# A change to a kernel

A Trainium2 kernel in raw Bass. Each change is traced through the code before it is run; then its result is given, and at the end why.

## The inputs

From the reference program:

~~~python
D_MODEL = 1024
BATCH = 1
SEQ = 512
DEPTH = 2
N_A_LAYERS = DEPTH // 2
N_B_LAYERS = DEPTH - N_A_LAYERS
D_FF = 2816
RMS_EPS = 1e-6
RWKV_HEAD_DIM = 64
RWKV_HEADS = D_MODEL // RWKV_HEAD_DIM
D_DECAY_LORA = 64
D_AAA_LORA = 64
D_MV_LORA = 32
D_GATE_LORA = 64
GN_EPS = 64e-5
DIL_GROUPS = ((128, 1), (512, 4), (2048, 16))
N_GROUPS = len(DIL_GROUPS)
ATTN_HEAD_DIM = 64
ATTN_HEADS = D_MODEL // ATTN_HEAD_DIM
Q_WIDTH = N_GROUPS * ATTN_HEADS * ATTN_HEAD_DIM
NEG_INF = -1e30
kernel_name = "rwkv7_yoco_dilated_macaron"
_drawn_inputs = setup_inputs
def setup_inputs(seed: int = 0) -> dict:
    key = jax.random.key(seed)
    ks = iter(jax.random.split(key, 40))
    f32 = jnp.float32
    D, F, NA, NB = D_MODEL, D_FF, N_A_LAYERS, N_B_LAYERS
    H, N = RWKV_HEADS, RWKV_HEAD_DIM
    def nrm(shape, scale):
        return jax.random.normal(next(ks), shape, f32) * scale
    def gain(shape):
        return 1.0 + nrm(shape, 0.02)
    def unif(shape, lo, hi):
        return jax.random.uniform(next(ks), shape, f32, lo, hi)
    return {
        "x": nrm((BATCH, SEQ, D), 1.0),
        "ffn_norm": gain((DEPTH, 2, D)),
        "ffn_w_in": nrm((DEPTH, 2, D, 2 * F), D ** -0.5),
        "ffn_w_out": nrm((DEPTH, 2, F, D), F ** -0.5),
        "mix_norm": gain((DEPTH, D)),
        "rwkv_mu": unif((NA, 6, D), 0.0, 1.0),
        "rwkv_w_rkv": nrm((NA, 3, D, D), D ** -0.5),
        "rwkv_w0": unif((NA, D), -5.0, -1.0),
        "rwkv_w1": nrm((NA, D, D_DECAY_LORA), D ** -0.5),
        "rwkv_w2": nrm((NA, D_DECAY_LORA, D), 0.1 * D_DECAY_LORA ** -0.5),
        "rwkv_a0": nrm((NA, D), 0.1),
        "rwkv_a1": nrm((NA, D, D_AAA_LORA), D ** -0.5),
        "rwkv_a2": nrm((NA, D_AAA_LORA, D), 0.5 * D_AAA_LORA ** -0.5),
        "rwkv_v0": 1.0 + nrm((NA - 1, D), 0.1),
        "rwkv_v1": nrm((NA - 1, D, D_MV_LORA), D ** -0.5),
        "rwkv_v2": nrm((NA - 1, D_MV_LORA, D), 0.5 * D_MV_LORA ** -0.5),
        "rwkv_g1": nrm((NA, D, D_GATE_LORA), D ** -0.5),
        "rwkv_g2": nrm((NA, D_GATE_LORA, D), D_GATE_LORA ** -0.5),
        "rwkv_k_k": 0.85 + nrm((NA, D), 0.05),
        "rwkv_k_a": 1.0 + nrm((NA, D), 0.05),
        "rwkv_r_k": nrm((NA, H, N), 0.1),
        "rwkv_ln_w": gain((NA, D)),
        "rwkv_ln_b": nrm((NA, D), 0.02),
        "rwkv_w_o": nrm((NA, D, D), D ** -0.5),
        "kv_norm": gain((D,)),
        "w_kv": nrm((D, 2 * Q_WIDTH), D ** -0.5),
        "k_norm": gain((N_GROUPS, ATTN_HEAD_DIM)),
        "attn_w_q": nrm((NB, D, Q_WIDTH), D ** -0.5),
        "q_norm": gain((NB, N_GROUPS, ATTN_HEAD_DIM)),
        "attn_w_o": nrm((NB, ATTN_HEADS * ATTN_HEAD_DIM, D), (ATTN_HEADS * ATTN_HEAD_DIM) ** -0.5),
    }
def setup_inputs(seed=0):
    import zlib
    import numpy as np
    out = dict(_drawn_inputs(seed))
    spreads = {}
    factors = {'ffn_norm': 3.323,
     'mix_norm': 2.884,
     'rwkv_w1': 8.0,
     'rwkv_w2': 8.0,
     'rwkv_k_k': 3.06,
     'rwkv_ln_w': 5.329,
     'rwkv_ln_b': 5.223,
     'kv_norm': 8.0,
     'k_norm': 8.0,
     'q_norm': 8.0}
    for name, (base, spread) in spreads.items():
        noise = np.random.default_rng([zlib.crc32(name.encode()), seed]).standard_normal(out[name].shape)
        drawn = base * np.exp(spread * noise) if base else spread * noise
        out[name] = __import__('jax').numpy.asarray(drawn.astype(out[name].dtype))
    for name, factor in factors.items():
        out[name] = (out[name] * factor).astype(out[name].dtype)
    return out
~~~

## The kernel

This version passes the check below. Parts that the changes do not touch are left out, as marked.

~~~python
from contextlib import ExitStack
import numpy as np
import concourse.bass as bass
from concourse import mybir
F32 = mybir.dt.float32
F32R = mybir.dt.float32r
ALU = mybir.AluOpType
ACT = mybir.ActivationFunctionType
AX = mybir.AxisListType
BF16 = mybir.dt.bfloat16
NEG = -1e30
P = 128
SLOTS = 4
# ... lines 14 to 25 stand in the diff
    _, T, D = x_in.shape
    KT = D // P
    FF = a["ffn_w_out"].shape[2]
    FT = FF // P
    TB = T // P
# ... lines 31 to 36 left out
    with ctx:
# ... lines 38 to 42 left out
        bank = [ctx.enter_context(nc.psum_tensor(f"bank{i}", [P, 512], F32)) for i in range(8)]
        def tensors(stack, **shapes):
            return [stack.enter_context(nc.sbuf_tensor(n, [P, *sh], dt)) for n, (sh, dt) in shapes.items()]
        CH, HD = 64, 64
        NC, UNITS = T // CH, 2 * TB
        x, w_hi, ident, ones, par, stat = tensors(
            ctx, x=((KT, T), F32), w_hi=((SLOTS, CHUNK), F32R), ident=((P,), F32), ones=((P,), F32),
            par=((232,), F32), stat=((4, 16), F32))
        with ExitStack() as c:
            am, inv_x, inv_g = tensors(c, am=((2, UNITS, 4 * P), F32), inv_x=((2, 4, P), F32), inv_g=((2, 4, P), F32))
# ... lines 53 to 55 left out
        with ExitStack() as c:
            xg_hi, xg_lo, hid_hi, hid_lo, gate, up = tensors(
                c, xg_hi=((KT, T), F32R), xg_lo=((KT, T), F32R), hid_hi=((FT, T), F32R), hid_lo=((FT, T), F32R),
                gate=((2, T), F32), up=((2, T), F32))
        with ExitStack() as c:
            x_rows, par_rows = tensors(c, x_rows=((TB, D), F32), par_rows=((2, P), F32))
        with ExitStack() as c:
            with ExitStack() as c1:
                h, mixed, mix_hi, mix_lo, lora1 = tensors(
                    c1, h=((KT, T + 1), F32), mixed=((4, T), F32), mix_hi=((4, T), F32R), mix_lo=((4, T), F32R),
# ... lines 66 to 78 stand in the diff
            k_all, r_all, v_all, lora_u, lora2 = tensors(
                c, k_all=((KT, T), F32), r_all=((KT, T), F32), v_all=((TB, D), F32), lora_u=((3, T), F32),
                lora2=((2, D), F32))
        NG = a["k_norm"].shape[0]
        HEADS = D // HD
        with ExitStack() as c:
# ... lines 85 to 91 left out
            _, q_all = tensors(c, xg_again=((2 * KT, T), F32), q_all=((KT, NG, T), F32))
# ... lines 93 to 122 left out
        for i, (name, _) in enumerate(vectors):
            PAR[name] = i * KT
        ROWS_A = P // KT
        def col(name, k):
            return par[:, PAR[name] + k:PAR[name] + k + 1]
        PAR_QK = len(vectors) * KT
# ... lines 129 to 144 left out
        work_done = sem("work_done")
        work_read = [sem(f"work_read{i}") for i in range(2)]
        EVENTS = dict(
            undecay=1, decay=1, kkr=1, sq=1, scan_p=NC, scan_r=NC, floor=1, inv=1, spread_pre=1, tk=1, kp=1, kka=1, bt=1,
            kt=1, ar=4, pend=1, rk=1, firstm=2, first=2, t=10, x=10, g=10, gs=10, u=10, us=10, z=NC, zs=NC, sa=NC, sas=NC,
            st=NC - 1, decayed=NC - 2, state=NC - 1, y=NC, ys=1, ysq=1, ginv=1, groot=1, spread_post=1, yl=1, biased=1,
            y_hi=1, y_lo=1)
# ... lines 152 to 159 left out
        w_landed = [[sem(f"w_landed{i}_{h}") for h in range(2)] for i in range(SLOTS)]
# ... lines 161 to 187 left out
        keys_landed = [[sem(f"keys_landed{i}_{g}") for g in range(3)] for i in range(2)]
        values_landed = [[sem(f"values_landed{i}_{g}") for g in range(3)] for i in range(2)]
# ... lines 190 to 202 left out
        def load_chunk(sp, c, halves, i=None, step=0):
            s = c % SLOTS
            if i is not None or c >= SLOTS:
                sp.wait_ge(w_lo_ready, plus(c - SLOTS + 1, i, step))
# ... lines 207 to 214 left out
        def split_hi(act, c, i=None, step=0):
            s = c % SLOTS
            for h in range(2):
                act.wait_ge(w_landed[s][h], plus((c // SLOTS + 1) * 16, i, step * 16 // SLOTS))
            if i is not None or c >= SLOTS:
                act.wait_ge(w_used, plus(c - SLOTS + 1, i, step))
            act.activation(w_hi[:, s, :], w_raw[:, s, :], ACT.Copy).then_inc(w_hi_ready, 1)
        def split_lo(pool, c, i=None, step=0):
            s = c % SLOTS
            pool.wait_ge(w_hi_ready, plus(c + 1, i, step))
            pool.tensor_tensor(w_lo[:, s, :], w_raw[:, s, :], w_hi[:, s, :].bitcast(F32),
                               ALU.subtract).then_inc(w_lo_ready, 1)
# ... lines 227 to 252 left out
        def update_dve(dve, ph):
# ... lines 254 to 263 left out
                dve.scalar_tensor_tensor(x[:, m], bank[m][:, :], ph["scale"], x[:, m],
                                         ALU.mult, ALU.add).then_inc(x_new, 1)
            def low(m):
                dve.wait_ge(xg_hi_ready, KT * p + m + 1)
                dve.scalar_tensor_tensor(xg_lo[:, m], x[:, m], col(ph["gain"], m), xg_hi[:, m].bitcast(F32),
                                         ALU.mult, ALU.subtract).then_inc(xg_lo_ready, 1)
# ... lines 270 to 288 left out
        def update_act(act, ph):
# ... lines 290 to 292 left out
            for m in range(KT):
                act.wait_ge(x_new, KT * u + m + 1)
                if p is not None:
                    act.activation(xg_hi[:, m], x[:, m], ACT.Copy, scale=col(ph["gain"], m)).then_inc(xg_hi_ready, 1)
                if st is not None:
                    if KT * st + m >= 2:
                        act.wait_ge(ssq_ready, KT * st + m - 1)
                    act.activation(square[:, m % 2], x[:, m], ACT.Square).then_inc(sq_ready, 1)
# ... lines 301 to 353 left out
        def ffn_act(act, ph):
            n, c0 = ph["n"], ph["c0"]
            base = ph["nth"] * FT
            def silus(t, i=None):
                for f in range(2):
                    act.wait_ge(gate_scaled, plus(base + t + f + 1, i, 4))
                    act.activation(gate[:, f], gate[:, f], ACT.Silu).then_inc(silu_done, 1)
                for f in range(2):
                    act.wait_ge(hid_done, plus(base + t + f + 1, i, 4))
                    act.activation(hid_hi[:, bass.ds(plus(t + f, i, 4), 1), :], up[:, f:f + 1, :],
                                   ACT.Copy).then_inc(hid_hi_ready, 1)
# ... lines 365 to 381 left out
        def ffn_dve(dve, ph):
            n, c0 = ph["n"], ph["c0"]
            base = ph["nth"] * FT
            def evacuate(t, half, i=None):
# ... lines 386 to 394 left out
                for f in range(2):
                    dve.wait_ge(silu_done, plus(base + t + f + 1, i, 4))
                    dve.wait_ge(up_scaled, plus(base + t + f + 1, i, 4))
                    dve.tensor_tensor(up[:, f], gate[:, f], up[:, f], ALU.mult).then_inc(hid_done, 1)
                for f in range(2):
                    dve.wait_ge(hid_hi_ready, plus(base + t + f + 1, i, 4))
                    tile = bass.ds(plus(t + f, i, 4), 1)
                    dve.tensor_tensor(hid_lo[:, tile, :], up[:, f:f + 1, :], hid_hi[:, tile, :].bitcast(F32),
                                      ALU.subtract).then_inc(hid_lo_ready, 1)
# ... lines 404 to 414 left out
        def ffn_pe(pe, ph):
# ... lines 416 to 450 left out
            def rows(c, k, order, start=False, stop=False, i=None):
# ... lines 452 to 468 left out
        def start_load(sp):
# ... lines 470 to 472 left out
            for i, v in enumerate((a["k_norm"], a["q_norm"][0])):
                row = PAR_QK - P + i * NG
                for half in range(2):
                    sp.dma_start(par_rows[row:row + NG, 1, half * HD:(half + 1) * HD], v).then_inc(par_landed, 16)
            for b in range(TB):
                sp.dma_start(x_rows[:, b, :], x_in[0, b * P:(b + 1) * P, :]).then_inc(x_landed[b], 16)
        def start_pool(pool):
            pool.memset(ident[:, :], 0.0).then_inc(id_zero, 1)
# ... lines 481 to 484 left out
        def start_pe(pe):
# ... lines 486 to 495 left out
            pe.transpose(bank[0][:, 0:P], par_rows[:, 0, :], ident[:, :]).then_inc(par_turned, 1)
            pe.transpose(bank[1][:, 0:rows_b], par_rows[0:rows_b, 1, :], ident[0:rows_b, 0:rows_b]).then_inc(par_turned, 1)
        def start_act(act):
            rows_b = PAR_EXT - P
            act.wait_ge(par_turned, 2)
            act.activation(par[:, 0:P], bank[0][:, 0:P], ACT.Copy).then_inc(par_ready, 1)
            act.activation(par[:, P:P + rows_b], bank[1][:, 0:rows_b], ACT.Copy).then_inc(par_ready, 1)
# ... lines 503 to 505 left out
        HD = 64
        PAIRS_H = D // P
        CH = 64
        NC = T // CH
        UNITS = 2 * TB
# ... lines 511 to 515 left out
        LEVELS = [1, 2, 4, 8, 16, 32]
# ... lines 517 to 523 left out
        def mix_act(act, n, c0):
# ... lines 525 to 530 left out
            act.activation(mixed[:, s], h[:, k, 0:T], ACT.Copy, scale=col(f"mu{j}", k)).then_inc(shift_scaled, 1)
# ... lines 532 to 536 left out
        def mix_hi_act(act, n, c0):
# ... lines 538 to 541 left out
            act.activation(mix_hi[:, s], mixed[:, s], ACT.Copy).then_inc(mix_hi_ready, 1)
        def mix_lo_dve(dve, n):
            s, t = n % RING, n - LORA_TILES
            dve.wait_ge(mix_hi_ready, t + 1)
            dve.tensor_tensor(mix_lo[:, s], mixed[:, s], mix_hi[:, s].bitcast(F32),
                              ALU.subtract).then_inc(mix_lo_ready, 1)
        def rwkv_load(sp, ph):
# ... lines 549 to 555 left out
            sp.dma_start(lora2[0:HD, 0], a["rwkv_w2"][0]).then_inc(lora_landed, 16)
            sp.dma_start(lora2[HD:P, 0], a["rwkv_a2"][0]).then_inc(lora_landed, 16)
            sp.dma_start(lora2[0:HD, 1], a["rwkv_g2"][0]).then_inc(lora_landed, 16)
# ... lines 559 to 581 left out
        def lora_act(act, j):
            act.wait_ge(mix_used, KT * (j + 1))
            act.wait_ge(lora_zero, 2)
            if j == 0:
                act.activation(lora_u[0:HD, 0], bank[0][0:HD, :], ACT.Tanh).then_inc(lora_ready, 1)
            elif j == 1:
                act.activation(lora_u[HD:P, 1], bank[1][HD:P, :], ACT.Copy).then_inc(lora_ready, 1)
            else:
                act.activation(lora_u[0:HD, 2], bank[2][0:HD, :], ACT.Sigmoid).then_inc(lora_ready, 1)
        def copy_projection(act, i, c0):
            for m in range(8):
# ... lines 593 to 600 left out
                act.activation(dst, bank[m][:, :], ACT.Copy).then_inc(projection_copied, 1)
        def rwkv_project_dve(dve, ph):
# ... lines 603 to 608 left out
            dve.memset(lora_u[:, :, :], 0.0).then_inc(lora_zero, 1)
            dve.memset(lora2[:, 1], 0.0).then_inc(lora_zero, 1)
# ... lines 611 to 620 left out
        def rwkv_project_pe(pe, ph):
# ... lines 622 to 633 left out
            for i in range(3):
                for k in range(KT):
# ... lines 636 to 639 left out
                    for m in range(8):
# ... lines 641 to 649 left out
                            last = products_turned(pe, bank[m][:, :], s, m % 2 * 512,
                                                   mix_hi[:, ms, m // 2 * P:m // 2 * P + P],
                                                   mix_lo[:, ms, m // 2 * P:m // 2 * P + P], k == 0, k == KT - 1)
                        if k == KT - 1 and m < 7:
# ... lines 654 to 670 stand in the diff
        def work_free(pe, q, w):
            n = work_at[q, w]
            if n >= 2:
                pe.wait_ge(work_read[n % 2], n // 2)
        def work_full(eng, q, w):
            if q >= 0:
                eng.wait_ge(work_done, work_at[q, w] + 1)
        def read_work(ins, q, w):
            ins.then_inc(work_read[work_at[q, w] % 2], 1)
        def after_read(eng, q, w):
            if q >= 0:
                n = work_at[q, w]
                eng.wait_ge(work_read[n % 2], n // 2 + 1)
        def need(eng, name, q, n=None):
            per = EVENTS[name]
            if q >= 0 and per * q + (per if n is None else n) > 0:
                eng.wait_ge(S[name], per * q + (per if n is None else n))
        def done(ins, name):
# ... lines 689 to 712 stand in the diff
                                    ident[:, :])
            last.then_inc(work_done, 1)
# ... lines 715 to 728 stand in the diff
            work_full(act, q, "za")
# ... lines 730 to 764 stand in the diff
            done(dve.tensor_scalar(kkr[:, :], k_all[:, q], col("rwkv_k_k", q), None, ALU.mult), "kkr")
            need(dve, "pend", q - 1)
            need(dve, "decay", q)
            for c in range(NC):
                done(dve.tensor_tensor_scan(pcum[:, c, 1:CH + 1], dec[:, c * CH:(c + 1) * CH], ones[:, 0:CH],
                                            1.0, ALU.mult, ALU.mult), "scan_p")
# ... lines 771 to 776 stand in the diff
            need(dve, "floor", q)
# ... lines 778 to 784 stand in the diff
            read_work(dve.tensor_tensor(kkr[:, :], kkr[:, :], work_bank(q, "inorm")[:, :], ALU.mult), q, "inorm")
            after_read(dve, q, "za")
            after_read(dve, q, "inorm")
# ... lines 788 to 792 left out
            for hh in range(2):
                done(dve.scalar_tensor_tensor(chunks(ar[:, q % 2, hh, 0]), pcum[:, :, 0:CH], head_mask[:, 2 + hh:3 + hh],
                                              chunks(kkr[:, :]), ALU.mult, ALU.mult), "ar")
                done(dve.scalar_tensor_tensor(chunks(ar[:, q % 2, hh, 1]), pcum[:, :, 1:CH + 1], head_mask[:, hh:hh + 1],
                                              chunks(r_all[:, q]), ALU.mult, ALU.mult), "ar")
# ... lines 798 to 803 stand in the diff
            work_full(dve, q, "bonus")
            after_read(dve, q, "turn_v")
            if q >= 2:
                need(dve, "biased", q - 2)
            read_work(dve.tensor_tensor(bonus_v[:, q % 2], work_bank(q, "bonus")[:, :], vt[:, :], ALU.mult), q, "bonus")
        def pre_pool(pool, q, _):
# ... lines 810 to 813 left out
            need(pool, "scan_r", q)
            need(pool, "kka", q)
            done(pool.tensor_tensor(bt[:, :], bt[:, :], kt[:, :], ALU.mult), "bt")
# ... lines 817 to 825 stand in the diff
                o = work_bank(q, f"unit{u}")
# ... lines 827 to 855 stand in the diff
                done(dve.tensor_tensor(inv_u[:, q % 2, us, :], am[:, q % 2, us, 0:P],
                                       level_mask[:, 0:1, :].to_broadcast([P, BATCH, P]), ALU.mult), "firstm")
# ... lines 858 to 898 stand in the diff
                need(pe, "us", q)
                after_read(pe, q, "turn_k")
                after_read(pe, q, "turn_b")
            if c > 0:
                need(pe, "state", q, c)
            for hh in range(2):
                u, dst = hh * TB + b, bank[4][rows, hh * HD:(hh + 1) * HD]
                if c > 0:
                    pe.matmul(dst, ar[:, q % 2, hh, 0, b * P + o:b * P + o + CH], state[:, c % 2, :], start=True, stop=False)
# ... lines 908 to 918 stand in the diff
                              v_all[rows, b, q * P + hh * HD:q * P + (hh + 1) * HD], start=True, stop=False)
                    if hh == 0:
                        need(pe, "sas", q, c + 1)
                    last = pe.matmul(bank[6][hh * HD:(hh + 1) * HD, 0:HD],
                                     btok[rows, q % 2, b * P + hh * HD:b * P + (hh + 1) * HD],
                                     sas[rows, hh * HD:(hh + 1) * HD], start=False, stop=True)
                done(last, "st")
            else:
                need(pe, "sas", q, c + 1)
            if c == 0:
                need(pe, "ys", q - 1)
            for hh in range(2):
                u, dst = hh * TB + b, bank[7][hh * HD:(hh + 1) * HD, c * CH:(c + 1) * CH]
                if c > 0:
                    pe.matmul(dst, state[:, c % 2, :], ar[:, q % 2, hh, 1, b * P + o:b * P + o + CH], start=True, stop=False)
                pe.matmul(dst, v_all[:, b, q * P + hh * HD:q * P + (hh + 1) * HD], am[:, q % 2, u, 384 + o:384 + o + CH],
                          start=c == 0, stop=False)
# ... lines 936 to 955 stand in the diff
            nxt = state[:, (c + 1) % 2, :]
            if c == 0:
                need(dve, "y", q - 1)
                need(dve, "pend", q)
# ... lines 960 to 998 stand in the diff
            after_read(dve, q, "var")
# ... lines 1000 to 1010 stand in the diff
            need(dve, "biased", q)
            work_full(dve, q, "gate")
            ins = dve.tensor_tensor(ys[:, :], ys[:, :], work_bank(q, "gate")[:, :], ALU.mult)
            read_work(ins, q, "gate")
# ... lines 1015 to 1023 stand in the diff
            def chain(ins):
                nonlocal count
                count += 1
# ... lines 1027 to 1052 left out
                chain(pool.memset(head_mask[half * HD:(half + 1) * HD, i:i + 1], value))
            chain(pool.memset(pcum[:, :, 0:1], 1.0))
            pool.memset(zs[:, :], 0.0).then_inc(masks_ready, 1)
        def rwkv_act(act, ph):
# ... lines 1057 to 1063 stand in the diff
        def rwkv_dve(dve, ph):
            rwkv_project_dve(dve, ph)
# ... lines 1066 to 1077 stand in the diff
            rwkv_project_pe(pe, ph)
            pe.wait_ge(projection_copied, 24)
            pe.wait_ge(masks_ready, 1)
            for kind, q, n in steps:
# ... lines 1082 to 1106 left out
        def qkv_source(kind, g, hf, j):
            w, first = (a["attn_w_q"][0], 0) if kind == "q" else (a["w_kv"], 0 if kind == "k" else NG * D)
# ... lines 1109 to 1118 left out
        def store_group(sp, ph, gi):
            kind, g, hf = ph["groups"][gi]
# ... lines 1121 to 1132 left out
        def banks_free(pe, ph, gi, b):
            if gi < 2:
                return
            kind, g, hf = ph["groups"][gi - 2]
# ... lines 1137 to 1175 left out
        def qkv_act(act, ph):
            act.wait_ge(root_ready, ph["stat"] + 1)
            for gi, (kind, g, hf) in enumerate(ph["groups"]):
# ... lines 1179 to 1183 left out
                if kind == "v":
# ... lines 1185 to 1187 left out
                    for b in range(0, TB, 2):
                        act.activation(stage[:, gi % 2, b], bank[4 * (gi % 2) + b][:, :], ACT.Copy,
                                       scale=rs_col(g, b)).then_inc(v_even, 1)
                    continue
                n = NORMED[kind, g, hf]
                for b in range(TB):
                    if n > 0:
                        act.wait_ge(group_turned, TB * (n - 1) + b + 1)
                    act.activation(raw[:, b], bank[4 * (gi % 2) + b][:, :], ACT.Copy,
                                   scale=rs_col(g, b)).then_inc(group_raw, 1)
                for b in range(TB):
# ... lines 1199 to 1201 left out
                    act.activation(raw_sq[:, b % 2], raw[:, b], ACT.Square).then_inc(group_squared, 1)
                act.wait_ge(group_inv, n + 1)
                act.activation(group_stat[:, 3, :], group_stat[:, 2, :], ACT.Sqrt).then_inc(group_root, 1)
                for b in range(0, TB, 2):
# ... lines 1206 to 1208 left out
                    act.activation(*group_place(kind, g, hf, gi, b), ACT.Copy, **gain_of(kind, g)).then_inc(staged_even, 1)
# ... lines 1210 to 1261 left out
        def qkv_pool(pool, ph):
# ... lines 1263 to 1267 left out
            steps = attn_mask_steps(pool)
            pool.wait_ge(x_new, KT * (ph["x"] + 1))
            for t in range(max(n, len(steps))):
                if t < n:
                    split_lo(pool, c + t)
                if t < len(steps):
                    if t < n:
                        pool.wait_ge(w_lo_ready, c + t + 1)
                    steps[t]().then_inc(attn_mask_step, 1)
# ... lines 1277 to 1279 left out
        def attn_mask_steps(pool):
            causal, band = masks_f[:, 0], masks_f[:, 1]
            res = [lambda: pool.memset(masks_f[:, :, :], 0.0),
# ... lines 1283 to 1426 left out
        def attn_act(act, ph):
            qkv_act(act, ph)
            for i in range(NU + 2):
# ... lines 1430 to 1439 left out
                if i >= 2:
                    q, f, hh = UNITS_A[i - 2]
                    if hh == 1:
# ... lines 1443 to 1447 left out
                        act.activation(dst, src, ACT.Copy).then_inc(u_copied[f], 1)
                if 1 <= i <= NU:
# ... lines 1450 to 1452 left out
                    act.activation(probs_t[:, (i - 1) % 2, 0:4], bank[4][:, :].rearrange("p (n t) -> p n t", t=P),
                                   ACT.Copy).then_inc(turn_read[0], 1)
# ... lines 1455 to 1457 left out
            for q in range(PAIRS_H):
                act.wait_ge(weighted, 3 * (q + 1))
                act.activation(o_hl[:, q, 0], q_all[:, q, 0], ACT.Copy).then_inc(o_hi_ready, 1)
# ... lines 1461 to 1463 left out
        def attn_dve(dve, ph):
# ... lines 1465 to 1503 left out
            dve.tensor_tensor(joint[:, 1], joint[:, 0], neg0, ALU.subtract).then_inc(merged, 1)
            dve.tensor_tensor(joint[:, 2], joint[:, 0], neg1, ALU.subtract).then_inc(merged, 1)
# ... lines 1506 to 1522 left out
            for q in range(PAIRS_H):
# ... lines 1524 to 1532 left out
                dve.tensor_tensor(o_hl[:, q, 1], q_all[:, q, 0], o_hl[:, q, 0].bitcast(F32),
                                  ALU.subtract).then_inc(o_lo_ready, 1)
# ... lines 1535 to 1595 left out
        def _(sp):
# ... lines 1597 to 1601 left out
        def _(pool):
# ... lines 1603 to 1608 left out
        def _(act):
# ... lines 1610 to 1617 left out
        def _(dve):
# ... lines 1619 to 1625 left out
        def _(pe):
# ... lines 1627 to 1644 left out
~~~

## The check

Each version is built for the chip and then run in the instruction-level simulator with its race detector on. The run must end, and the outputs must be finite and agree with the reference within bounds. A version can fail by a data race, a semaphore race, a deadlock, NaN or inf, wrong values, a read of memory that it has not written, or a refusal by the build. The simulator fills memory that was never written with NaN and refuses most reads of bytes that still belong to an earlier tile.

## Change 1, to the kernel above

~~~diff
--- before.py
+++ after.py
@@ -14,12 +14,29 @@
 LEAD = SLOTS - 1
 CHUNK = 1024
 KV_PHASE = 3
-MIXER_SMALL = 16960
+MIXER_SMALL = 17056
+def front_steps(q, levels):
+    res = [("zwza", q, 0), ("norm", q, 0), ("inorm", q, 0), ("bonus", q, 0), ("turn_bk", q, 0)]
+    res += [("units", q, u) for u in range(4)] + [("turn", q, 0)]
+    for l in range(1, levels):
+        res += [("lift", q, l), ("join", q, l)] + ([("flip", q, l)] if l < levels - 1 else [])
+    return res
+def back_steps(q, chunks):
+    res = []
+    for c in range(chunks):
+        res += [("z", q, c), ("sa", q, c), ("y", q, c)]
+    return res + [("mean", q, 0), ("var", q, 0), ("ivar", q, 0), ("gate", q, 0)]
 def rwkv_steps(pairs, levels, chunks):
-    steps = []
+    steps = front_steps(0, levels)
     for q in range(pairs):
-        steps += [("pre", q, 0), ("units", q, 0)] + [("level", q, l) for l in range(1, levels)]
-        steps += [("scan", q, c) for c in range(chunks)] + [("post", q, 0)]
+        back = back_steps(q, chunks)
+        front = front_steps(q + 1, levels) if q + 1 < pairs else []
+        given = 0
+        for i, step in enumerate(back):
+            steps.append(step)
+            upto = (i + 1) * len(front) // len(back)
+            steps += front[given:upto]
+            given = upto
     return steps
 def build(nc, a, out, lo=0, upto=99):
     x_in = a["x"]
@@ -66,13 +83,14 @@
                     lora1=((3, KT, HD), F32))
             with ExitStack() as c2:
                 (inv_u, ar, btok, ktok, pcum, dec, bt, kt, kkr, sqt, rk, vt, bonus_v, ys, spread_t, unit_mask, level_mask,
-                 head_ones, head_mean, head_mask, cst, pend, state, decayed, zs, sas) = tensors(
+                 head_ones, head_mean, head_mask, cst, pend, state, decayed, zs, sas, ysqt, spread_y) = tensors(
                     c2, inv_u=((2, UNITS, P), F32), ar=((2, 2, 2, T), F32), btok=((2, T), F32), ktok=((2, T), F32),
                     pcum=((NC, CH + 1), F32), dec=((T,), F32), bt=((T,), F32), kt=((T,), F32), kkr=((T,), F32),
                     sqt=((T,), F32), rk=((T,), F32), vt=((T,), F32), bonus_v=((2, T), F32), ys=((T,), F32),
                     spread_t=((8, HD), F32), unit_mask=((4 * P,), F32), level_mask=((6, P), F32), head_ones=((P,), F32),
                     head_mean=((P,), F32), head_mask=((4,), F32), cst=((6, 8), F32), pend=((2, NC), F32),
-                    state=((2, HD), F32), decayed=((HD,), F32), zs=((2 * HD,), F32), sas=((2 * HD,), F32))
+                    state=((2, HD), F32), decayed=((HD,), F32), zs=((2 * HD,), F32), sas=((2 * HD,), F32),
+                    ysqt=((T,), F32), spread_y=((8, HD), F32))
             tensors(c, both=((MIXER_SMALL,), F32))
             with ExitStack() as c3:
                 y_hi, y_lo = tensors(c3, y_hi=((KT, T), F32R), y_lo=((KT, T), F32R))
@@ -654,17 +672,13 @@
                             last.then_inc(projected, 1)
                     last.then_inc(w_used, 1)
         BATCH = 4
-        WORK_PRE = ["zw", "za", "norm", "inorm", "turn_b", "turn_k", "turn_v", "bonus"]
-        WORK_POST = ["mean", "var", "ivar", "gate"]
         steps = rwkv_steps(PAIRS_H, len(LEVELS), NC)
+        WORK = dict(zwza=["zw", "za"], norm=["norm"], inorm=["inorm"], bonus=["turn_v", "bonus"],
+                    turn_bk=["turn_b", "turn_k"], mean=["mean"], var=["var"], ivar=["ivar"], gate=["gate"])
         work_order = []
-        for kind, q, _ in steps:
-            if kind == "pre":
-                work_order += [(q, w) for w in WORK_PRE]
-            if kind == "units":
-                work_order += [(q, f"unit{u}") for u in range(UNITS)]
-            if kind == "post":
-                work_order += [(q, w) for w in WORK_POST]
+        for kind, q, n in steps:
+            names = [f"unit{2 * n}", f"unit{2 * n + 1}"] if kind == "units" else WORK.get(kind, [])
+            work_order += [(q, w) for w in names]
         work_at = {w: i for i, w in enumerate(work_order)}
         def work_bank(q, w):
             return bank[work_at[q, w] % 2]
@@ -689,24 +703,22 @@
             ins.then_inc(S[name], 1)
         def chunks(t):
             return t.rearrange("p (c t) -> p c t", t=CH)
-        def pre_pe(pe, q, _):
+        def zwza_pe(pe, q, _):
             for w, j in (("zw", 0), ("za", 1)):
                 work_free(pe, q, w)
                 pe.matmul(work_bank(q, w)[:, :], lora2[:, 0, q * P:(q + 1) * P], lora_u[:, j],
                           start=True, stop=True).then_inc(work_done, 1)
+        def norm_pe(pe, q, _):
             work_free(pe, q, "norm")
             need(pe, "sq", q)
             for b in range(TB):
                 last = pe.matmul(work_bank(q, "norm")[:, 2 * b:2 * b + 2], sqt[:, b * P:(b + 1) * P], head_mask[:, 0:2],
                                  start=True, stop=True)
             last.then_inc(work_done, 1)
-            spread_heads_pe(pe, q, "inorm", 1)
-            for w, t, e in (("turn_b", bt, "bt"), ("turn_k", kt, "kt")):
-                work_free(pe, q, w)
-                need(pe, e, q)
-                for b in range(TB):
-                    last = pe.transpose(work_bank(q, w)[:, b * P:(b + 1) * P], t[:, b * P:(b + 1) * P], ident[:, :])
-                last.then_inc(work_done, 1)
+        def inorm_pe(pe, q, _):
+            need(pe, "spread_pre", q)
+            spread_heads_pe(pe, q, "inorm", spread_t)
+        def bonus_pe(pe, q, _):
             work_free(pe, q, "turn_v")
             for b in range(TB):
                 last = pe.transpose(work_bank(q, "turn_v")[:, b * P:(b + 1) * P], v_all[:, b, q * P:(q + 1) * P],
@@ -715,14 +727,20 @@
             work_free(pe, q, "bonus")
             need(pe, "rk", q)
             pe.matmul(work_bank(q, "bonus")[:, :], head_ones[:, :], rk[:, :], start=True, stop=True).then_inc(work_done, 1)
-        def spread_heads_pe(pe, q, w, n):
+        def turn_bk_pe(pe, q, _):
+            for w, t, e in (("turn_b", bt, "bt"), ("turn_k", kt, "kt")):
+                work_free(pe, q, w)
+                need(pe, e, q)
+                for b in range(TB):
+                    last = pe.transpose(work_bank(q, w)[:, b * P:(b + 1) * P], t[:, b * P:(b + 1) * P], ident[:, :])
+                last.then_inc(work_done, 1)
+        def spread_heads_pe(pe, q, w, source):
             work_free(pe, q, w)
-            need(pe, ("spread_pre", "spread_post")[n - 1], q)
             for b in range(TB):
-                last = pe.matmul(work_bank(q, w)[:, b * P:(b + 1) * P], spread_t[:, 2 * b:2 * b + 2, :], ident[:, :],
+                last = pe.matmul(work_bank(q, w)[:, b * P:(b + 1) * P], source[:, 2 * b:2 * b + 2, :], ident[:, :],
                                  start=True, stop=True)
             last.then_inc(work_done, 1)
-        def pre_act(act, q, _):
+        def zwza_act(act, q, _):
             work_full(act, q, "zw")
             need(act, "scan_p", q - 1)
             read_work(act.activation(dec[:, :], work_bank(q, "zw")[:, :], ACT.Sigmoid, bias=col("rwkv_w0", q)), q, "zw")
@@ -730,35 +748,30 @@
             work_full(act, q - 1, f"unit{UNITS - 1}")
             read_work(act.activation(bt[:, :], work_bank(q, "za")[:, :], ACT.Sigmoid, bias=col("rwkv_a0", q)), q, "za")
             need(act, "kkr", q)
-            last_sq_use(act, q)
+            work_full(act, q - 1, "norm")
             done(act.activation(sqt[:, :], kkr[:, :], ACT.Square), "sq")
             after_read(act, q, "zw")
             done(act.activation(kt[:, :], dec[:, :], ACT.Exp, scale=DECAY), "undecay")
             need(act, "undecay", q)
             done(act.activation(dec[:, :], dec[:, :], ACT.Exp, scale=-DECAY), "decay")
+        def norm_act(act, q, _):
             work_full(act, q, "norm")
             need(act, "floor", q - 1)
             read_work(act.activation(cst[:, 0, :], work_bank(q, "norm")[:, 0:8], ACT.Sqrt), q, "norm")
+        def bonus_act(act, q, _):
+            after_read(act, q - 1, "bonus")
+            read_work_copy(act, q, "turn_v", vt[:, :])
+        def turn_bk_act(act, q, _):
             if q >= 2:
                 need(act, "st", q - 2)
             read_work_copy(act, q, "turn_b", btok[:, q % 2])
             read_work_copy(act, q, "turn_k", ktok[:, q % 2])
-            after_read(act, q - 1, "bonus")
-            read_work_copy(act, q, "turn_v", vt[:, :])
         def read_work_copy(act, q, w, dst):
             work_full(act, q, w)
             read_work(act.activation(dst, work_bank(q, w)[:, :], ACT.Copy), q, w)
-        def last_sq_use(act, q):
-            before = [w for w in work_order[:work_at[q, "norm"]] if w[1] in ("var", "norm")]
-            if before:
-                work_full(act, *before[-1])
-        def spread_source_dve(dve, q, row, n):
-            before = [w for w in work_order[:work_at[q, "inorm" if n == 1 else "ivar"]] if w[1] in ("inorm", "ivar")]
-            if before:
-                work_full(dve, *before[-1])
-            done(dve.tensor_copy(spread_t[:, :, :], cst[:, row, :].unsqueeze(2).to_broadcast([P, 8, HD])),
-                 ("spread_pre", "spread_post")[n - 1])
-        def pre_dve(dve, q, _):
+        def spread_source_dve(dve, source, row, name):
+            done(dve.tensor_copy(source[:, :, :], cst[:, row, :].unsqueeze(2).to_broadcast([P, 8, HD])), name)
+        def zwza_dve(dve, q, _):
             need(dve, "sq", q - 1)
             need(dve, "ar", q - 1)
             need(dve, "kka", q - 1)
@@ -771,6 +784,7 @@
             for c in range(NC):
                 done(dve.tensor_tensor_scan(kt[:, c * CH:(c + 1) * CH], kt[:, c * CH:(c + 1) * CH], ones[:, 0:CH],
                                             1.0, ALU.mult, ALU.mult), "scan_r")
+        def norm_dve(dve, q, _):
             after_read(dve, q, "norm")
             need(dve, "inv", q - 1)
             done(dve.tensor_scalar(cst[:, 1, :], cst[:, 0, :], 1e-12, None, ALU.max), "floor")
@@ -778,7 +792,9 @@
             need(dve, "spread_pre", q - 1)
             done(dve.reciprocal(cst[:, 2, :], cst[:, 1, :]), "inv")
             need(dve, "inv", q)
-            spread_source_dve(dve, q, 2, 1)
+            work_full(dve, q - 1, "inorm")
+            spread_source_dve(dve, spread_t, 2, "spread_pre")
+        def inorm_dve(dve, q, _):
             work_full(dve, q, "inorm")
             need(dve, "kkr", q)
             need(dve, "sq", q)
@@ -798,6 +814,7 @@
             if q >= 2:
                 need(dve, "state", q - 2)
             done(dve.tensor_copy(pend[:, q % 2, :], pcum[:, :, CH]), "pend")
+        def bonus_dve(dve, q, _):
             need(dve, "kp", q)
             done(dve.scalar_tensor_tensor(rk[:, :], r_all[:, q], col("rwkv_r_k", q), k_all[:, q],
                                           ALU.mult, ALU.mult), "rk")
@@ -817,9 +834,9 @@
             need(pool, "kp", q)
             need(pool, "bt", q)
             done(pool.tensor_tensor(kt[:, :], k_all[:, q], kt[:, :], ALU.mult), "kt")
-        def units_pe(pe, q, _):
+        def units_pe(pe, q, n):
             need(pe, "ar", q)
-            for u in range(UNITS):
+            for u in (2 * n, 2 * n + 1):
                 hh, b = u // TB, u % TB
                 blk = slice(b * P, (b + 1) * P)
                 work_free(pe, q, f"unit{u}")
@@ -827,29 +844,16 @@
                 rhs = ar[:, q % 2, hh, :, blk]
                 pe.matmul(o[:, 0:256], bt[:, blk], rhs, start=True, stop=True)
                 pe.matmul(o[:, 256:512], kt[:, blk], rhs, start=True, stop=True).then_inc(work_done, 1)
-            for v in range(2):
-                need(pe, "first", q, v + 1)
-                need(pe, "us", q - 1)
-                for u in range(BATCH):
-                    last = pe.transpose(bank[2 + v][:, u * P:(u + 1) * P], inv_u[:, q % 2, v * BATCH + u, :], ident[:, :])
-                done(last, "t")
-        def units_act(act, q, _):
-            for v in range(2):
-                turn_x_act(act, q, v, 0)
-        def turn_x_act(act, q, v, l):
-            need(act, "t", q, 2 * l + v + 1)
-            if l == 0:
-                need(act, "g", q - 1)
-            done(act.activation(inv_x[:, v], bank[2 + v][:, :].rearrange("p (u t) -> p u t", t=P), ACT.Copy), "x")
-        def units_dve(dve, q, _):
-            for u in range(UNITS):
+        def units_dve(dve, q, n):
+            for u in (2 * n, 2 * n + 1):
                 work_full(dve, q, f"unit{u}")
                 if u == 0:
                     need(dve, "y", q - 2)
                     need(dve, "us", q - 1)
                 read_work(dve.tensor_tensor(am[:, q % 2, u, :], work_bank(q, f"unit{u}")[:, :], unit_mask[:, :],
                                             ALU.mult), q, f"unit{u}")
-            for v in range(2):
+            if n % 2 == 1:
+                v = n // 2
                 us = slice(v * BATCH, (v + 1) * BATCH)
                 after_read(dve, q, f"unit{v * BATCH + BATCH - 1}")
                 after_read(dve, q, f"unit{v * BATCH + BATCH - 2}")
@@ -858,41 +862,52 @@
                 need(dve, "firstm", q, v + 1)
                 done(dve.tensor_tensor(inv_u[:, q % 2, us, :], inv_u[:, q % 2, us, :],
                                        ident[:, :].unsqueeze(1).to_broadcast([P, BATCH, P]), ALU.add), "first")
-        def level_pe(pe, q, l):
+        def turn_pe_units(pe, q, _):
+            for v in range(2):
+                need(pe, "first", q, v + 1)
+                need(pe, "us", q - 1)
+                for u in range(BATCH):
+                    last = pe.transpose(bank[2 + v][:, u * P:(u + 1) * P], inv_u[:, q % 2, v * BATCH + u, :], ident[:, :])
+                done(last, "t")
+        def turn_act_units(act, q, l):
+            for v in range(2):
+                need(act, "t", q, 2 * l + v + 1)
+                if l == 0:
+                    need(act, "g", q - 1)
+                done(act.activation(inv_x[:, v], bank[2 + v][:, :].rearrange("p (u t) -> p u t", t=P), ACT.Copy), "x")
+        def lift_pe(pe, q, l):
             for v in range(2):
                 need(pe, "x", q, 2 * (l - 1) + v + 1)
                 for u in range(BATCH):
                     last = pe.matmul(bank[2 + v][:, u * P:(u + 1) * P], am[:, q % 2, v * BATCH + u, 0:P],
                                      inv_x[:, v, u, :], start=True, stop=True)
                 done(last, "g")
+        def lift_dve(dve, q, l):
+            for v in range(2):
+                need(dve, "g", q, 2 * (l - 1) + v + 1)
+                done(dve.tensor_tensor(inv_g[:, v], bank[2 + v][:, :].rearrange("p (u t) -> p u t", t=P),
+                                       level_mask[:, l:l + 1, :].to_broadcast([P, BATCH, P]), ALU.mult), "gs")
+        def join_pe(pe, q, l):
             for v in range(2):
                 need(pe, "gs", q, 2 * (l - 1) + v + 1)
                 for u in range(BATCH):
                     last = pe.matmul(bank[2 + v][:, u * P:(u + 1) * P], inv_g[:, v, u, :],
                                      inv_u[:, q % 2, v * BATCH + u, :], start=True, stop=True)
                 done(last, "u")
-            if l < len(LEVELS) - 1:
-                for v in range(2):
-                    need(pe, "us", q, 2 * (l - 1) + v + 1)
-                    for u in range(BATCH):
-                        last = pe.transpose(bank[2 + v][:, u * P:(u + 1) * P], inv_u[:, q % 2, v * BATCH + u, :],
-                                            ident[:, :])
-                    done(last, "t")
-        def level_act(act, q, l):
-            if l < len(LEVELS) - 1:
-                for v in range(2):
-                    turn_x_act(act, q, v, l)
-        def level_dve(dve, q, l):
-            for v in range(2):
-                need(dve, "g", q, 2 * (l - 1) + v + 1)
-                done(dve.tensor_tensor(inv_g[:, v], bank[2 + v][:, :].rearrange("p (u t) -> p u t", t=P),
-                                       level_mask[:, l:l + 1, :].to_broadcast([P, BATCH, P]), ALU.mult), "gs")
+        def join_dve(dve, q, l):
             for v in range(2):
                 us = slice(v * BATCH, (v + 1) * BATCH)
                 need(dve, "u", q, 2 * (l - 1) + v + 1)
                 done(dve.tensor_tensor(inv_u[:, q % 2, us, :], inv_u[:, q % 2, us, :],
                                        bank[2 + v][:, :].rearrange("p (u t) -> p u t", t=P), ALU.add), "us")
-        def scan_pe(pe, q, c):
+        def flip_pe(pe, q, l):
+            for v in range(2):
+                need(pe, "us", q, 2 * (l - 1) + v + 1)
+                for u in range(BATCH):
+                    last = pe.transpose(bank[2 + v][:, u * P:(u + 1) * P], inv_u[:, q % 2, v * BATCH + u, :],
+                                        ident[:, :])
+                done(last, "t")
+        def z_pe(pe, q, c):
             b, o = c // 2, c % 2 * CH
             rows = slice(o, o + CH)
             if c == 0:
@@ -908,11 +923,31 @@
                 last = pe.matmul(dst, am[:, q % 2, u, 256 + o:256 + o + CH],
                                  v_all[:, b, q * P + hh * HD:q * P + (hh + 1) * HD], start=c == 0, stop=True)
             done(last, "z")
+        def z_act(act, q, c):
+            rows = slice(c % 2 * CH, c % 2 * CH + CH)
+            need(act, "z", q, c + 1)
+            done(act.activation(zs[rows, :], bank[4][rows, 0:2 * HD], ACT.Copy), "zs")
+        def z_dve(dve, q, c):
+            if 0 < c < NC - 1:
+                need(dve, "state", q, c)
+                done(dve.tensor_scalar(decayed[:, :], state[:, c % 2, :], pend[:, q % 2, c:c + 1], None, ALU.mult),
+                     "decayed")
+        def sa_pe(pe, q, c):
+            b, o = c // 2, c % 2 * CH
+            rows = slice(o, o + CH)
             need(pe, "zs", q, c + 1)
             for hh in range(2):
                 last = pe.matmul(bank[5][rows, hh * HD:(hh + 1) * HD], inv_u[:, q % 2, hh * TB + b, rows],
                                  zs[:, hh * HD:(hh + 1) * HD], start=True, stop=True)
             done(last, "sa")
+        def sa_act(act, q, c):
+            rows = slice(c % 2 * CH, c % 2 * CH + CH)
+            need(act, "sa", q, c + 1)
+            need(act, "y", q, c - 1)
+            done(act.activation(sas[rows, :], bank[5][rows, 0:2 * HD], ACT.Copy), "sas")
+        def y_pe(pe, q, c):
+            b, o = c // 2, c % 2 * CH
+            rows = slice(o, o + CH)
             if c < NC - 1:
                 for hh in range(2):
                     pe.matmul(bank[6][hh * HD:(hh + 1) * HD, 0:HD], ktok[rows, q % 2, b * P + hh * HD:b * P + (hh + 1) * HD],
@@ -936,20 +971,11 @@
                 last = pe.matmul(dst, sas[rows, hh * HD:(hh + 1) * HD], am[rows, q % 2, u, 128 + o:128 + o + CH],
                                  start=False, stop=True)
             done(last, "y")
-        def scan_act(act, q, c):
-            rows = slice(c % 2 * CH, c % 2 * CH + CH)
-            need(act, "z", q, c + 1)
-            done(act.activation(zs[rows, :], bank[4][rows, 0:2 * HD], ACT.Copy), "zs")
-            need(act, "sa", q, c + 1)
-            need(act, "y", q, c - 1)
-            done(act.activation(sas[rows, :], bank[5][rows, 0:2 * HD], ACT.Copy), "sas")
-        def scan_dve(dve, q, c):
+        def y_dve(dve, q, c):
             if c == NC - 1:
                 return
             p_end = pend[:, q % 2, c:c + 1]
             if c > 0:
-                need(dve, "state", q, c)
-                done(dve.tensor_scalar(decayed[:, :], state[:, c % 2, :], p_end, None, ALU.mult), "decayed")
                 need(dve, "decayed", q, c)
             need(dve, "st", q, c + 1)
             need(dve, "y", q, c)
@@ -960,39 +986,32 @@
                 done(dve.tensor_scalar(nxt, bank[6][:, 0:HD], p_end, None, ALU.mult), "state")
             else:
                 done(dve.scalar_tensor_tensor(nxt, bank[6][:, 0:HD], p_end, decayed[:, :], ALU.mult, ALU.add), "state")
-        def post_pe(pe, q, _):
+        def mean_pe(pe, q, _):
             work_free(pe, q, "mean")
             need(pe, "ys", q)
             pe.matmul(work_bank(q, "mean")[:, :], head_mean[:, :], ys[:, :], start=True, stop=True).then_inc(work_done, 1)
+        def mean_act(act, q, _):
+            need(act, "y", q)
+            need(act, "y_lo", q - 1)
+            done(act.activation(ys[:, :], bank[7][:, :], ACT.Copy), "ys")
+        def mean_dve(dve, q, _):
+            work_full(dve, q, "mean")
+            read_work(dve.tensor_tensor(ys[:, :], ys[:, :], work_bank(q, "mean")[:, :], ALU.subtract), q, "mean")
+        def var_pe(pe, q, _):
             work_free(pe, q, "var")
             need(pe, "ysq", q)
             for b in range(TB):
-                last = pe.matmul(work_bank(q, "var")[:, 2 * b:2 * b + 2], sqt[:, b * P:(b + 1) * P], head_mask[:, 0:2],
+                last = pe.matmul(work_bank(q, "var")[:, 2 * b:2 * b + 2], ysqt[:, b * P:(b + 1) * P], head_mask[:, 0:2],
                                  start=True, stop=True)
             last.then_inc(work_done, 1)
-            spread_heads_pe(pe, q, "ivar", 2)
-            work_free(pe, q, "gate")
-            pe.matmul(work_bank(q, "gate")[:, :], lora2[:, 1, q * P:(q + 1) * P], lora_u[:, 2],
-                      start=True, stop=True).then_inc(work_done, 1)
-        def post_act(act, q, _):
-            need(act, "y", q)
-            need(act, "y_lo", q - 1)
-            done(act.activation(ys[:, :], bank[7][:, :], ACT.Copy), "ys")
+        def var_act(act, q, _):
             after_read(act, q, "mean")
-            before = [w for w in work_order[:work_at[q, "var"]] if w[1] in ("var", "norm")]
-            work_full(act, *before[-1])
-            done(act.activation(sqt[:, :], ys[:, :], ACT.Square), "ysq")
+            work_full(act, q - 1, "var")
+            done(act.activation(ysqt[:, :], ys[:, :], ACT.Square), "ysq")
             need(act, "ginv", q)
             need(act, "spread_post", q - 1)
             done(act.activation(cst[:, 5, :], cst[:, 4, :], ACT.Sqrt), "groot")
-            after_read(act, q, "ivar")
-            done(act.activation(ys[:, :], ys[:, :], ACT.Identity, bias=col("rwkv_ln_b", q), scale=col("rwkv_ln_w", q)), "yl")
-            after_read(act, q, "gate")
-            need(act, "rk", q)
-            done(act.activation(y_hi[:, q], ys[:, :], ACT.Copy), "y_hi")
-        def post_dve(dve, q, _):
-            work_full(dve, q, "mean")
-            read_work(dve.tensor_tensor(ys[:, :], ys[:, :], work_bank(q, "mean")[:, :], ALU.subtract), q, "mean")
+        def var_dve(dve, q, _):
             work_full(dve, q, "var")
             need(dve, "ginv", q - 1)
             read_work(dve.tensor_scalar(cst[:, 3, :], work_bank(q, "var")[:, 0:8], 1.0 / HD, GN_EPS, ALU.mult, ALU.add), q, "var")
@@ -1000,11 +1019,28 @@
             need(dve, "groot", q - 1)
             done(dve.reciprocal(cst[:, 4, :], cst[:, 3, :]), "ginv")
             need(dve, "groot", q)
-            spread_source_dve(dve, q, 5, 2)
+            work_full(dve, q - 1, "ivar")
+            spread_source_dve(dve, spread_y, 5, "spread_post")
+        def ivar_pe(pe, q, _):
+            need(pe, "spread_post", q)
+            spread_heads_pe(pe, q, "ivar", spread_y)
+        def ivar_act(act, q, _):
+            after_read(act, q, "ivar")
+            done(act.activation(ys[:, :], ys[:, :], ACT.Identity, bias=col("rwkv_ln_b", q), scale=col("rwkv_ln_w", q)), "yl")
+        def ivar_dve(dve, q, _):
             work_full(dve, q, "ivar")
             after_read(dve, q, "mean")
             need(dve, "ysq", q)
             read_work(dve.tensor_tensor(ys[:, :], ys[:, :], work_bank(q, "ivar")[:, :], ALU.mult), q, "ivar")
+        def gate_pe(pe, q, _):
+            work_free(pe, q, "gate")
+            pe.matmul(work_bank(q, "gate")[:, :], lora2[:, 1, q * P:(q + 1) * P], lora_u[:, 2],
+                      start=True, stop=True).then_inc(work_done, 1)
+        def gate_act(act, q, _):
+            after_read(act, q, "gate")
+            need(act, "rk", q)
+            done(act.activation(y_hi[:, q], ys[:, :], ACT.Copy), "y_hi")
+        def gate_dve(dve, q, _):
             need(dve, "yl", q)
             after_read(dve, q, "bonus")
             done(dve.tensor_tensor(ys[:, :], ys[:, :], bonus_v[:, q % 2], ALU.add), "biased")
@@ -1015,9 +1051,15 @@
             after_read(dve, q, "gate")
             need(dve, "y_hi", q)
             done(dve.tensor_tensor(y_lo[:, q], ys[:, :], y_hi[:, q].bitcast(F32), ALU.subtract), "y_lo")
-        STEP_PE = dict(pre=pre_pe, units=units_pe, level=level_pe, scan=scan_pe, post=post_pe)
-        STEP_ACT = dict(pre=pre_act, units=units_act, level=level_act, scan=scan_act, post=post_act)
-        STEP_DVE = dict(pre=pre_dve, units=units_dve, level=level_dve, scan=scan_dve, post=post_dve)
+        def no_step(engine, q, n):
+            pass
+        STEP_PE = dict(zwza=zwza_pe, norm=norm_pe, inorm=inorm_pe, bonus=bonus_pe, turn_bk=turn_bk_pe, units=units_pe,
+                       turn=turn_pe_units, lift=lift_pe, join=join_pe, flip=flip_pe, z=z_pe, sa=sa_pe, y=y_pe,
+                       mean=mean_pe, var=var_pe, ivar=ivar_pe, gate=gate_pe)
+        STEP_ACT = dict(zwza=zwza_act, norm=norm_act, bonus=bonus_act, turn_bk=turn_bk_act, turn=turn_act_units,
+                        flip=turn_act_units, z=z_act, sa=sa_act, mean=mean_act, var=var_act, ivar=ivar_act, gate=gate_act)
+        STEP_DVE = dict(zwza=zwza_dve, norm=norm_dve, inorm=inorm_dve, bonus=bonus_dve, units=units_dve, lift=lift_dve,
+                        join=join_dve, z=z_dve, y=y_dve, mean=mean_dve, var=var_dve, ivar=ivar_dve, gate=gate_dve)
         def pool_masks(pool):
             pool.wait_ge(projection_copied, 24)
             count = 0
@@ -1057,7 +1099,7 @@
             rwkv_project_act(act, ph)
             act.wait_ge(masks_ready, 1)
             for kind, q, n in steps:
-                STEP_ACT[kind](act, q, n)
+                STEP_ACT.get(kind, no_step)(act, q, n)
             for t in range(LEAD):
                 split_hi(act, ph["c0"] + 3 * KT + t)
             split_hi_run(act, ph["c0"] + 3 * KT + LEAD, min(KT, CHUNKS - ph["c0"] - 3 * KT - LEAD))
@@ -1066,12 +1108,12 @@
             dve.wait_ge(projection_copied, 24)
             dve.wait_ge(masks_ready, 1)
             for kind, q, n in steps:
-                STEP_DVE[kind](dve, q, n)
+                STEP_DVE.get(kind, no_step)(dve, q, n)
         def rwkv_pool(pool, ph):
             split_lo_run(pool, ph["c0"] + LEAD, 3 * KT - LEAD)
             pool_masks(pool)
             for kind, q, n in steps:
-                if kind == "pre":
+                if kind == "zwza":
                     pre_pool(pool, q, n)
             split_lo_run(pool, ph["c0"] + 3 * KT, min(KT + LEAD, CHUNKS - ph["c0"] - 3 * KT))
         def rwkv_pe(pe, ph):
~~~

### Trace

1. Hunks in order.
 - `MIXER_SMALL` 16960 to 17056; `front_steps`/`back_steps`; `rwkv_steps` interleaves front q+1 with back q.
 - c2 gains `ysqt=((T,), F32)` and `spread_y=((8, HD), F32)` at its end.
 - `work_order` is built from the finer steps; banks 0 and 1 alternate.
 - `pre_*` splits into zwza, norm, inorm, bonus, turn_bk; `last_sq_use` gives way to `work_full(act, q - 1, "norm")`.
 - `spread_source_dve` takes a buffer; its guard becomes `work_full` on the previous inorm or ivar.
 - `units` is cut to two units a step; turn, lift, join, flip use banks 2 and 3.
 - `scan` splits into z, sa, y on banks 4 to 7; `decayed` moves into `z_dve`.
 - `post` splits into mean, var, ivar, gate; var uses `ysqt`, ivar uses `spread_y`.
 - Dispatch uses `.get(kind, no_step)`; the pool runs at "zwza".

2. The schedule. T=512, so TB=4, NC=8, UNITS=8. Front has 5+4+1+14=24 steps, back 24+4=28. `upto = (i + 1) * 24 // 28` gives 0 at i=0, 1 at i=1, 21 at i=24 (mean), 24 at i=27. No front step is lost. All engines walk the same list, so a cycle needs a wait on a later step.

3. Work banks. For q=0: zw 0, za 1, norm 2, inorm 3, turn_v 4, bonus 5, turn_b 6, turn_k 7, units 8 to 15. `bonus_pe` issues turn_v then bonus, and `turn_bk_pe` issues turn_b then turn_k, matching the list. Does the move of turn_v ahead of turn_b break `work_free`? turn_b (6) waits `work_read[0] >= 3`, from zw, norm and turn_v; turn_v is read in `bonus_act`, an earlier step. Unit 7 (15) waits for 13, read in the preceding `units_dve`. Front q+1's units are front items 5 to 8, long before mean at i=24, so mean follows unit 7 on PE as in the list. Closed.

4. Can a wait point to a later step? `zwza_act` waits `kkr` from the same step, which depends on q-1 only. `norm_dve` waits the read in `norm_act`. `var_act` waits `ginv` from `var_dve`, which waits the var matmul, which needs `ysq` issued earlier in `var_act`. `z_dve` waits `state` q,c, made by y step c-1. `turn_bk_pe` waits `bt` and `kt` from the pool, fed by `inorm_dve`. No cycle appears in the printed lines.

5. Removed square guard. `sqt` now serves norm only; the next writer waits `work_full(act, q - 1, "norm")`, a work_done raised by the matmul that read it. `ysqt` is guarded by `work_full(act, q - 1, "var")`. Both close.

6. Two pairs in flight. `ar`, `am`, `inv_u`, `btok`, `ktok`, `pend`, `bonus_v` are indexed q % 2. Does front q+1 overwrite a slot pair q-1 still reads? `gate_dve` and `gate_act` of q-1 precede all of front q+1 on their queues and depend on y of q-1; `units_dve` also has `need(dve, "y", q - 2)` and `turn_bk_act` has `need(act, "st", q - 2)`. `bt` and `kt` are single; `work_full(act, q - 1, f"unit{UNITS - 1}")` covers their PE readers. Banks 2 and 3 belong to the inversion alone, 4 to 7 to the scan. The Trainium skill says the collision unit is bank by quadrant; z alternates rows 0-63 and 64-127, and the next z waits `state`. Closed.

7. Space of the overlay. `both=((MIXER_SMALL,), F32)` reserves what c1 and c2 overlay; k_all, r_all and so on follow it. c1: 4104+3·2048+1536=11784 words. c2, running total: inv_u 2048, ar 6144, btok and ktok 8192, pcum 8712, seven T tiles (dec, bt, kt, kkr, sqt, rk, vt) 12296, bonus_v 13320, ys 13832, spread_t 14344, unit_mask 14856, level_mask 15624, head_ones and head_mean 15880, head_mask 15884, cst 15932, pend 15948, state 16076, decayed 16140, zs 16268, sas 16396. The old reserve of 16960 left 564 words free. New: ysqt ends at 16908, spread_y at 17420.

8. The reserve is 17056, so 17420 − 17056 = 364 words (1456 bytes a partition) of `spread_y` lie past it; any alignment padding only adds. Does another region take those bytes? With c2 closed, `both` starts at the same base and the next allocation starts at word 17056. c3's y_hi starts there and closes, then k_all starts there. So, padding aside, spread_y words 148 to 511 are k_all[:, 0, 0:364] and also y_hi[:, 0, 0:364].

9. Does it matter for k_all? Pair 0's readers of k_all[:, 0] are kkr, kp, rk and the pool's kt, all in front 0. The first write of spread_y is `spread_source_dve(dve, spread_y, 5, "spread_post")` in var of q=0, after those through the units and the scan. No harm and no race there.

10. Does it matter for y_hi? `gate_act` q=0 writes `y_hi[:, 0]` after the ivar matmul has read spread_y, ordered by `after_read(act, q, "ivar")`. `gate_dve` then forms y_lo[:, 0]. In var of q=1, DVE executes `tensor_copy(source[:, :, :], ...)` into all 512 words of spread_y, which puts inverse deviations over y_hi[:, 0, 0:364]. This repeats through q=7. The write is ordered after y_hi by `need(dve, "y_hi", q)` before y_lo on the same queue, and after y_lo's read of y_hi by the next pair's `need(act, "y_lo", q - 1)` ahead of ys, the mean matmul and `work_full(dve, q, "mean")`, so nothing races and no wait prevents the overwrite.

11. Size of the damage. For at least 364 of 512 tokens, channels 0 to 127 enter the projection as group-norm inverse deviations of pair 7 in place of gated outputs; y_lo holds only the small remainder of the right values. The values are finite, since they come from a square root and a reciprocal with GN_EPS added. With `rwkv_ln_w` scaled by 5.329 the true values are not small, so the residual x is visibly off for most tokens.

12. Dispatch. STEP_PE has every kind, so indexing it directly is safe; ACT lacks inorm, units, lift, join and y, DVE lacks turn_bk, turn, flip and sa, and `no_step` handles those.

13. Weighing. Semaphores, banks and step order close. The overlay sum does not: spread_y overruns by at least 364 words and destroys part of y_hi on every schedule, in ordered fashion. The forecast is finite wrong values; a complaint about bytes last written through another tensor is a lesser possibility.

Verdict before the run: it gives wrong values (chance of passing: 6 in 100).

### Result

The version read memory that it had not written, or went out of bounds.

~~~text
RuntimeError: Attempt to read data for sbuf tensor y_hi (id: 63) accessed memory that's potentially conflicting with
  - spread_y (line 62, 
~~~

## Trying a fix

Steps 7, 8 and 10 found this fault: the message's y_hi read meets bytes of spread_y, whose end at word 17420 passes the 17056 of MIXER_SMALL. The message is cut after "line 62,". The repair must reserve all of c2, padding included; only that constant does so.

~~~diff
--- before.py
+++ after.py
@@ -15,5 +15,5 @@
 CHUNK = 1024
 KV_PHASE = 3
-MIXER_SMALL = 17056
+MIXER_SMALL = 17456
 def front_steps(q, levels):
     res = [("zwza", q, 0), ("norm", q, 0), ("inorm", q, 0), ("bonus", q, 0), ("turn_bk", q, 0)]
~~~

With 17456 words reserved, spread_y ends at 17420 with 36 words left for padding, so k_all and y_hi start beyond it. The cost is 400 words, 1600 bytes a partition. The printed mixer tensors with the am block and the fixed tensors come to about 52312 words, under the 53248 of 208 KiB, but left-out allocations could use the rest. A semaphore fault hidden behind the read is the other, smaller risk. Chance of passing: 83 in 100.

The patched version passed the check.

The run confirms that the larger reservation ends the refused read; the patched version was not run on a chip. It cures the fault, giving up 400 words a partition and no part of the change. "Only that constant does so" is too strong: the size in `tensors(c, both=((MIXER_SMALL,), F32))`, or a smaller `c2`, would serve too. The pass shows that the left-out allocations fit, which the forecast left open.

## Why change 1 failed

A hand-written reservation must cover the larger of the overlays that share its bytes, because the next allocation starts where it ends. An overlay may run past it only into bytes whose contents the next tensors do not need at the same time, as step 9 finds for `k_all`. The code sets this up by closing `c2` before `both` is allocated. Before the change the old reserve exceeded `c2` by 564 words, padding aside, so its tensors stayed clear of those that follow. By the code's addresses a chip would be harmed too: the overwrite is real and ordered, so the projection, whose lines are left out, would read wrong numbers (not run).

The trace in hindsight. Steps 7, 8 and 10 found the cause, and their counts hold, padding aside. Step 13 went wrong in the kind of failure. It called a complaint about "bytes last written through another tensor" a "lesser possibility" and chose finite wrong values, as if the run would reach the comparison of outputs.

The check's own text points the other way: the simulator "refuses most reads of bytes that still belong to an earlier tile". Steps 10 and 11 had already set out such a read: `y_hi` read after all pairs, with bytes last written under the name `spread_y`. The run stopped at a read of `y_hi`, before the outputs were compared. The message does not say which read it was; by the order in step 10 it is the one after all pairs, in lines left out. Step 11 describes what would follow on hardware, not what the check reports first.

The conclusions of steps 3 to 6 on waits and banks agree with the patched version, which keeps all that code, changes only the constant and passes. Step 2 says too much with "a cycle needs a wait on a later step": a cycle of waits between engines can also close inside one step, so same-step waits need the check that step 4 gives some of them.

To carry over. When tensors are added to a region overlaid on a hand-written reservation, add up the region in words against the constant. If a tensor runs over and its neighbour's overwritten bytes are later read before the neighbour rewrites them, expect this simulator, which refuses most such reads, to refuse that read before any output is compared.
